# A change to a kernel

A Trainium2 kernel in raw Bass. Each change is traced through the code before it is run; then its result is given, and at the end why.

## The inputs

From the reference program:

~~~python
D_MODEL = 1024
BATCH = 1
SEQ = 512
DEPTH = 2
CHUNK = 64
Q_BLOCK = 128
EPS = 1e-6
SSD_HEAD_DIM = 64
SSD_WIDTH = D_MODEL // 2
SSD_HEADS = SSD_WIDTH // SSD_HEAD_DIM
SSD_GROUPS = 2
SSD_STATE = 64
CONV_WIDTH = 4
XBC_WIDTH = SSD_WIDTH + 2 * SSD_GROUPS * SSD_STATE
POOL_WINDOWS = (2, 4, 8, 16)
POOL_GROUPS = len(POOL_WINDOWS)
POOL_WIDTH = D_MODEL // 4
POOL_GROUP_DIM = POOL_WIDTH // POOL_GROUPS
SB_HEAD_DIM = 64
SB_WIDTH = D_MODEL // 4
SB_HEADS = SB_WIDTH // SB_HEAD_DIM
MIX_WIDTH = SSD_WIDTH + POOL_WIDTH + SB_WIDTH
IN_WIDTH = SSD_WIDTH + XBC_WIDTH + SSD_HEADS + POOL_WIDTH + 3 * SB_WIDTH
PEER_HEADS = 8
PEER_TOPK = 16
N_KEYS = 128
N_EXPERTS = N_KEYS * N_KEYS
PEER_QDIM = 256
PEER_HALF = PEER_QDIM // 2
PEER_BLOCK = 128
kernel_name = "hybrid_ssd_pool_stickbreak_peer"
_drawn_inputs = setup_inputs
def setup_inputs(seed: int = 0):
    key = jax.random.key(seed)
    ks = jax.random.split(key, 22)
    L, D = DEPTH, D_MODEL
    f32 = jnp.float32
    nrm = jax.random.normal
    dt0 = jnp.exp(jax.random.uniform(ks[9], (L, SSD_HEADS), f32,
                                     float(np.log(1e-3)), float(np.log(1e-1))))
    return {
        'x': nrm(ks[0], (BATCH, SEQ, D), f32),
        'c': nrm(ks[1], (BATCH, D), f32),
        'ada_w': nrm(ks[2], (L, D, 6 * D), f32) * (0.5 * D ** -0.5),
        'ada_b': nrm(ks[3], (L, 6 * D), f32) * 0.01,
        'mix_norm_g': 1.0 + 0.05 * nrm(ks[4], (L, D), f32),
        'ffn_norm_g': 1.0 + 0.05 * nrm(ks[5], (L, D), f32),
        'w_in': nrm(ks[6], (L, D, IN_WIDTH), f32) * D ** -0.5,
        'conv_w': nrm(ks[7], (L, CONV_WIDTH, XBC_WIDTH), f32) * CONV_WIDTH ** -0.5,
        'conv_b': nrm(ks[8], (L, XBC_WIDTH), f32) * 0.01,
        'dt_bias': dt0 + jnp.log(-jnp.expm1(-dt0)),
        'a_log': jnp.log(jax.random.uniform(ks[10], (L, SSD_HEADS), f32, 1.0, 16.0)),
        'd_skip': 1.0 + 0.05 * nrm(ks[11], (L, SSD_HEADS), f32),
        'ssd_norm_g': 1.0 + 0.05 * nrm(ks[12], (L, SSD_WIDTH), f32),
        'pool_w': nrm(ks[13], (L, POOL_GROUPS, POOL_GROUP_DIM, POOL_GROUP_DIM), f32) * POOL_GROUP_DIM ** -0.5,
        'pool_scale': 1.0 + 0.1 * nrm(ks[14], (L, POOL_WIDTH), f32),
        'w_out': nrm(ks[15], (L, MIX_WIDTH, D), f32) * MIX_WIDTH ** -0.5,
        'peer_wq': nrm(ks[16], (L, D, PEER_HEADS * PEER_QDIM), f32) * D ** -0.5,
        'peer_keys': nrm(ks[17], (L, PEER_HEADS, 2, N_KEYS, PEER_HALF), f32) * PEER_HALF ** -0.5,
        'peer_u': nrm(ks[18], (L, N_EXPERTS, D), f32) * D ** -0.5,
        'peer_v': nrm(ks[19], (L, N_EXPERTS, D), f32),
        'final_norm_g': 1.0 + 0.05 * nrm(ks[20], (D,), f32),
    }
def setup_inputs(seed=0):
    import zlib
    import numpy as np
    out = dict(_drawn_inputs(seed))
    spreads = {}
    factors = {'conv_b': 3.489}
    for name, (base, spread) in spreads.items():
        noise = np.random.default_rng([zlib.crc32(name.encode()), seed]).standard_normal(out[name].shape)
        drawn = base * np.exp(spread * noise) if base else spread * noise
        out[name] = jnp.asarray(drawn.astype(out[name].dtype))
    for name, factor in factors.items():
        out[name] = (out[name] * factor).astype(out[name].dtype)
    return out
~~~

## The kernel

This version passes the check below. Parts that the changes do not touch are left out, as marked.

~~~python
from contextlib import ExitStack
import concourse.bass as bass
from concourse import mybir
F32 = mybir.dt.float32
F32R = mybir.dt.float32r
U32 = mybir.dt.uint32
ALU = mybir.AluOpType
ACT = mybir.ActivationFunctionType
AX = mybir.AxisListType
P = 128
LAYERS = 2
D = 1024
KT = D // P
T = 512
NT = T // P
EPS = 1e-6
HEADS = 8
# ... lines 18 to 25 left out
N_Q = 16
N_KEYS = 128
OUT0 = N_IN
WQ0 = OUT0 + N_OUT
U0 = WQ0 + N_Q
# ... lines 31 to 34 left out
PAD = 16
PJW = PAD + T
ADA_SETS = 3
ADA_COLS = 2 * D
ADA_GROUPS = ADA_COLS // T
# ... lines 40 to 42 left out
FIRST_ADA = (0, 2, 1, 4, 3, 6, 5, 7)
assert sorted(FIRST_ADA) == list(range(KT))
SEGS = 16
PH = 8
# ... lines 47 to 94 stand in the diff
          ("w_dt", KT * HEADS), ("pool_w", 2 * P)]
PCOL = {}
_c = 0
for _n, _w in PARAMS:
    PCOL[_n] = (_c, _w)
# ... lines 100 to 104 left out
assert [c for n in range(N_Q - 1) for c in chunks_of(n)] == list(range(GAP_ADA, ADA_CHUNKS))
# ... lines 106 to 112 left out
class Steps:
    def __init__(self, eng, sem, settled=None):
        self.eng, self.sem, self.settled, self.n = eng, sem, settled, 0
    def settle(self):
        self.eng.sem_inc(self.settled, 1)
    def mark(self, ins):
        ins.then_inc(self.sem, 1)
        self.n += 1
        return self.n
    def link(self, ins):
        ins.then_inc(self.sem, 1)
        self.n += 1
        self.eng.wait_ge(self.sem, self.n)
def build(nc, xT, cT, final_g, adaw, wst, params, keysT, u_0, u_1, v_0, v_1, g_dram, a_dram, outT):
    u_rows, v_rows = (u_0, u_1), (v_0, v_1)
    ctx = ExitStack()
    with ctx:
        def sb(name, shape, dt=F32, where=ctx):
            return where.enter_context(nc.sbuf_tensor(name, shape, dt))
        def sem(name):
            return ctx.enter_context(nc.semaphore(name))
        ident = sb("ident", [P, P])
        tri_le = sb("tri_le", [P, P])
        tri_ge = sb("tri_ge", [P, P])
# ... lines 137 to 143 stand in the diff
        par = sb("par", [P, NPAR])
# ... lines 145 to 150 stand in the diff
        w_hi = [sb(f"w_hi{s}", [P, KT, P], F32R) for s in range(2)]
        w_lo = [sb(f"w_lo{s}", [P, KT, P], F32R) for s in range(2)]
# ... lines 153 to 184 left out
        h32 = sb("h32", [P, KT, T], where=mixer)
# ... lines 186 to 217 left out
        mixer.close()
        mixed = h32
        router = ExitStack()
        sb("r_pad", [P, N_IN * PJW], where=router)
        sb("r_h32", [P, KT * T], where=router)
        sb("r_nrm", [P, 4 * T], where=router)
# ... lines 224 to 235 stand in the diff
        gcoef = sb("gcoef", [P, UG], where=router)
        router.close()
        r2 = ExitStack()
        i16 = sb("i16", [P, 2, NT, TOPK], U32, where=r2)
        sc2 = sb("sc2", [P, NT, N_KEYS], where=r2)
        cand = sb("cand", [P, PH, TOPK * TOPK], where=r2)
# ... lines 242 to 245 left out
        pick = sb("pick", [P, HK, TOPK], where=r2)
        route = sb("route", [P, 3, HK], where=r2)
        gsum = sb("gsum", [P, 2, PH], where=r2)
        r2.close()
        r3 = ExitStack()
        oneh = [sb(f"oneh{s}", [P, 2, QUAD, P], where=r3) for s in range(2)]
        stage = [sb(f"stage{s}", [P, N_KEYS, GCHUNK], where=r3) for s in range(2)]
# ... lines 253 to 266 stand in the diff
        ada_buf = sb("ada_buf", [P, ADA_SLOTS, ADA_COLS], where=late)
        sb("to_rows", [P, 29728 - 29056], where=late)
        ada_row = [sb(f"ada_row{s}", [P, T], where=late) for s in range(2)]
        late.close()
        def row_place(n):
            return h32[:, 5 + n, :] if n in (1, 2) else ada_row[n % 2][:, :]
        before_att = ExitStack()
        sb("to_zs", [P, 28192], where=before_att)
        pooled = sb("pooled", [P, 2, T], where=before_att)
        dt_part = pooled[:, 0, :]
        before_att.close()
        bank = [ctx.enter_context(nc.psum_tensor(f"bank{i}", [P, T], F32)) for i in range(8)]
# ... lines 279 to 309 left out
        s_dve = sem("dve_steps")
# ... lines 311 to 371 left out
        s_rt = sem("route_ready")
        s_rtt = sem("route_transposed")
        s_idx = sem("route_rows_ready")
        s_oh = sem("one_hots_ready")
        s_gh = sem("gated_one_hots_ready")
        s_hsh = sem("gather_rhs_shifted")
# ... lines 378 to 383 stand in the diff
        s_gm = sem("gate_matrices_done")
        s_gv = sem("gate_matrices_taken")
        s_gst = [sem(f"gates_stored{s}") for s in range(2)]
        s_gin = [sem(f"gates_in{s}") for s in range(2)]
        s_ast = [sem(f"act_stored{s}") for s in range(2)]
        s_ain = [sem(f"act_in{s}") for s in range(2)]
        s_cp = sem("coef_product_ready")
# ... lines 391 to 405 left out
        def _(sp):
            sp.dma_start(cond[:, :], cT).then_inc(s_cin, 16)
            for h in range(2):
                half = slice(h * KT // 2, (h + 1) * KT // 2)
                sp.dma_start(x[:, half, :], xT[:, half, :]).then_inc(s_in[h], 16)
# ... lines 411 to 419 left out
            def load_acts(l, g):
                s = g % 2
                if g >= 2:
                    sp.wait_ge(s_cp, l * N_KEYS + (g - 1) * GROUP)
                for q in range(2):
                    sp.wait_ge(s_ast[q], (l * GROUPS + g + 1) * 16)
# ... lines 426 to 432 left out
            sp.dma_start(par[:, :], params[0]).then_inc(s_par, 16)
            for k in (1, 3, 5):
                sp.dma_start(ada_place(k), adaw[0, k]).then_inc(s_ada0[k], 16)
            load_w(0, 0)
            sp.dma_start(ada_place(7), adaw[0, 7]).then_inc(s_ada0[7], 16)
            load_w(0, 1)
            load_w(0, 2)
            sp.dma_start(fin_g[:, :], final_g).then_inc(s_fgin, 16)
            for l in range(LAYERS):
                for n in range(0 if l > 0 else RAWS, STREAM):
                    if l > 0 and n == RAWS:
                        sp.wait_ge(s_gate, l + 1)
                        sp.dma_start(par[:, :], params[l]).then_inc(s_par, 16)
                    if n == OUT0 + 5:
                        sp.wait_ge(s_ymix, l + 1)
# ... lines 448 to 454 stand in the diff
                    if n == U0 + GATE1 + 12:
                        load_acts(l, 1)
                    if n == U0 + GATE1 + 14:
                        load_gates(l, 1)
                    if EV0 + 6 <= n < STREAM - 2 and (n - EV0 + 2) % GROUP == 0:
# ... lines 460 to 464 left out
            for k in range(KT):
                sp.wait_ge(s_fin, k + 1)
                sp.dma_start(outT[:, k, :], x[:, k, :]).then_inc(s_ret, 16)
            sp.wait_ge(s_ret, KT * 16)
        @block.gpsimd
        def _(pool):
# ... lines 471 to 473 left out
            pool.memset(ident[:, :], 0.0).then_inc(s_const, 1)
            pool.memset(tri_le[:, :], 1.0).then_inc(s_const, 1)
            pool.memset(tri_ge[:, :], 1.0).then_inc(s_const, 1)
# ... lines 477 to 483 stand in the diff
                               base=0, pattern=[[-1, P]], channel_multiplier=1).then_inc(s_const, 1)
            pool.affine_select(out=tri_le[:, :], in_=tri_le[:, :], compare_op=ALU.is_ge, fill=0.0,
                               base=0, pattern=[[1, P]], channel_multiplier=-1).then_inc(s_const, 1)
            pool.affine_select(out=tri_ge[:, :], in_=tri_ge[:, :], compare_op=ALU.is_ge, fill=0.0,
                               base=0, pattern=[[-1, P]], channel_multiplier=1).then_inc(s_const, 1)
            pool.affine_select(out=tri_lt[:, :], in_=tri_lt[:, :], compare_op=ALU.is_gt, fill=0.0,
                               base=0, pattern=[[1, P]], channel_multiplier=-1).then_inc(s_const, 1)
# ... lines 491 to 509 left out
                                   ALU.subtract).then_inc(s_wl, 1)
            def gather(l, k):
# ... lines 512 to 517 stand in the diff
                    in_offset=bass.IndirectOffsetOnAxis(ap=gidx[:, k % UG:k % UG + 1], axis=0)
                ).then_inc(s_g[n % RING], 16)
# ... lines 520 to 537 left out
        def _(act):
# ... lines 539 to 574 left out
            for l in range(LAYERS):
# ... lines 576 to 695 left out
                for n in range(N_Q):
# ... lines 697 to 699 left out
                    nc.scalar.activation(qT[:, s, :], bank[s][:, :], ACT.Copy).then_inc(s_taken, 1)
# ... lines 701 to 706 left out
                for n in range(N_KEYS):
                    for q in quads_of(n):
                        act.wait_ge(s_oh, l * QUADS + q + 1)
                        for t in range(QUAD):
                            oh = oneh[q % OH_SLOTS][:, 1, t, :]
                            ins = nc.scalar.activation(oh, oh, ACT.Copy, scale=idxT[:, 2, q * QUAD + t:q * QUAD + t + 1])
                        ins.then_inc(s_gh, 1)
# ... lines 714 to 717 left out
                    nc.scalar.activation(act_out[:, p % 2, n % 2, :], bank[n % 2][:, 0:TD], ACT.Gelu).then_inc(s_taken, 1)
                    if n == 1:
# ... lines 720 to 741 stand in the diff
                        e = slice(part * STORE_KEYS, (part + 1) * STORE_KEYS)
                        act.wait_ge(s_gv, l * QUADS + (c + 1) * CHUNK_QUADS + 2)
                        act.dma_start(g_dram[c][:, e, :].rearrange("p e t -> p (e t)"),
                                      stage[c % 2][:, e, :].rearrange("p e t -> p (e t)")).then_inc(s_gst[c % 2], 16)
                    if n >= N_KEYS - 2:
                        b = n - (N_KEYS - 2)
                        act.wait_ge(s_cp, l * N_KEYS + b + 1)
                        nc.scalar.activation(c_hi[:, b, :], coef[:, b, :], ACT.Copy).then_inc(s_chi, 1)
                act.wait_ge(s_gd, l * GATHERS + UG)
                nc.scalar.activation(gcoef[:, :], gact[:, :], ACT.Gelu).then_inc(s_ga, 1)
                for b in range(N_KEYS):
                    if b + 2 < N_KEYS:
                        act.wait_ge(s_cp, l * N_KEYS + b + 3)
                        nc.scalar.activation(c_hi[:, (b + 2) % GROUP, :], coef[:, b % 2, :], ACT.Copy).then_inc(s_chi, 1)
# ... lines 756 to 764 left out
        def _(pe):
            mm = nc.tensor.matmul
# ... lines 767 to 806 left out
            for l in range(LAYERS):
# ... lines 808 to 1109 left out
                def u_tile(n, s):
                    project(l, U0 + n, s, tokens=slice(TG, T))
                def route_rows(tt):
                    pe.wait_ge(s_rt, l * (NT - 1) + tt)
# ... lines 1114 to 1119 stand in the diff
                if l == 0:
                    modulation(1, 1, 4)
                    modulation(1, 2, 4)
                else:
# ... lines 1124 to 1130 stand in the diff
                        u_tile(i * 2 + j, j)
# ... lines 1132 to 1137 stand in the diff
                            u_tile(i * 2 + j, j)
# ... lines 1139 to 1146 stand in the diff
                            pe.wait_ge(s_gh, l * QUADS + u + 1 + i * per)
                            pe.wait_ge(s_gv, l * QUADS + u + 1 + i * per)
                            for t in range(QUAD):
# ... lines 1150 to 1155 stand in the diff
                def v_block(b, j, first=False, final=False):
                    pe.wait_ge(s_wh, l * STREAM + b + (EV0 + 1))
                    pe.wait_ge(s_wl, l * STREAM + b + (EV0 + 1))
                    pe.wait_ge(s_coef, l * N_KEYS + b + 1)
                    for k in (2, 3, 4, 5, 6, 7, 0, 1) if first else range(KT):
                        if first and k < 2:
                            pe.wait_ge(s_taken, l * TAKEN + TAKEN + 1 + k)
                        for w, c in ((w_hi, c_hi), (w_hi, c_lo), (w_lo, c_hi)):
                            last = mm(bank[k][:, TG:T], w[j % 2][:, k, :], c[:, j, :],
                                      start=(first and w is w_hi and c is c_hi), stop=(final and w is w_lo))
# ... lines 1166 to 1172 stand in the diff
                pe.wait_ge(s_gv, l * QUADS + QUADS + 2)
                if l == 0:
                    pe.wait_ge(s_modr, 1)
                for j in range(GROUP):
                    v_block(j, j, first=(j == 0))
# ... lines 1178 to 1186 left out
        def _(dve):
# ... lines 1188 to 1207 left out
            def modulated(l, which):
# ... lines 1209 to 1213 left out
                for k in range(KT):
                    dve.wait_ge(s_hh, l * HI_PARTS + (which * (KT + 4) + k + 1))
                    v.scalar_tensor_tensor(hL[:, k, :], h32[:, k, :], mod[:, 3 * which, k:k + 1],
                                           hH[:, k, :].bitcast(F32), ALU.add, ALU.subtract).then_inc(s_rhs, 1)
# ... lines 1218 to 1220 left out
            for j, p0, w in ((0, 0, 2), (0, 64, 4), (1, 0, 8), (1, 64, 16)):
                ins = v.tensor_scalar(inv_count[p0:p0 + 64, j, :], inv_count[p0:p0 + 64, j, :], float(w), None, ALU.min)
            ins.then_inc(s_const, 1)
            dve.wait_ge(s_const, 12)
# ... lines 1225 to 1230 stand in the diff
            for l in range(LAYERS):
                dve.wait_ge(s_par, (l + 1) * 16)
                v.memset(pj[:, 0:CONVS, 0:PAD], 0.0)
                v.memset(pj[:, XP0:XP0 + 2, 0:PAD], 0.0)
# ... lines 1235 to 1241 left out
                sums = bank[4] if l == 0 else mod_raw
# ... lines 1243 to 1249 left out
                for k in range(KT):
                    ins = v.tensor_scalar(h32[:, k, :], h32[:, k, :], mod[:, 0, k:k + 1], None, ALU.add)
                ins.then_inc(s_h32, 1)
                q = lambda n: tiny[:, n, :]
                def conv(j):
                    dve.wait_ge(s_taken, l * TAKEN + (XS0 + j + 3))
                    src = lambda w: pj[:, XS0 + j, PAD - 3 + w:PJW - 3 + w]
# ... lines 1257 to 1325 left out
                def scan_matrix(tt):
# ... lines 1327 to 1330 left out
                    for g in range(2):
                        dve.wait_ge(s_exp, l * 8 + tt * 2 + g + 1)
                        v.tensor_tensor(smat[:, g, :].rearrange("p (h c) -> p h c", h=4),
                                        seg[:, g, :].rearrange("p (h c) -> p h c", h=4),
                                        cbm[:, g, tt, :].unsqueeze(1).broadcast_to([P, 4, P]), ALU.mult).then_inc(s_sm, 1)
                def scan_taken(tt):
                    dve.wait_ge(s_y, l * NT + tt + 1)
                    if tt < NT - 1:
                        for g in range(2):
# ... lines 1340 to 1342 left out
                            if tt == 0:
                                ins = v.tensor_copy(st, gain)
                            else:
                                total = tiny[r, 13, tt * HEADS + 4 * g:tt * HEADS + 4 * g + 4].unsqueeze(2).broadcast_to([64, 4, HD])
                                link(v.tensor_tensor(st, st, total, ALU.mult))
                                ins = v.tensor_tensor(st, st, gain, ALU.add)
                            if g == 1:
                                ins.then_inc(s_st, 1)
                    if tt == 0:
                        v.tensor_copy(y_tok[:, tt, :], bank[3][:, :]).then_inc(s_yv, 1)
                    else:
                        for g in range(2):
                            c = slice(g * 256, (g + 1) * 256)
                            ins = v.tensor_tensor(heads(y_tok[:, tt, c]), heads(bank[4 + g][:, c]),
                                                  by_head(9, tt)[:, 4 * g:4 * g + 4, :], ALU.mult)
                        link(ins)
                        v.tensor_tensor(y_tok[:, tt, :], y_tok[:, tt, :], bank[3][:, :], ALU.add).then_inc(s_yv, 1)
                def zs_from(h, places, rows):
                    for i in rows:
# ... lines 1362 to 1367 stand in the diff
                    if n == 5:
                        time_step_log()
# ... lines 1370 to 1385 left out
                    if n == 13:
                        dve.wait_ge(s_pm, l + 1)
                        for j in range(2):
                            ins = v.tensor_scalar(mixed[:, 4 + j, :], bank[2 + 4 * j][:, :], pcol("pool_scale")[:, j:j + 1], None, ALU.mult)
                        ins.then_inc(s_pmv, 1)
# ... lines 1391 to 1406 left out
                    if n == 9:
                        dve.wait_ge(s_taken, l * TAKEN + (XP0 + 1 + 3))
                        link(v.tensor_tensor(pool_a[:, :, 1:], xp[:, :, 1:], xp[:, :, :PJW - 1], ALU.add))
# ... lines 1410 to 1421 stand in the diff
                    dve.wait_ge(s_yt, l * 4 + j + 1)
                    v.scalar_tensor_tensor(xbc[:, j, :], xbc[:, j, :], pcol("d_skip")[:, j:j + 1],
                                           bank[Y_BANK[j]][:, :], ALU.mult, ALU.add).then_inc(s_ydv, 1)
                dve.wait_ge(s_zsi, l + 1)
                dve.wait_ge(s_ydv, l * 4 + 4)
                for j in range(4):
                    v.tensor_tensor(xbc[:, j, :], xbc[:, j, :], pj[:, Z0 + j, PAD:PJW], ALU.mult).then_inc(s_ygv, 1)
# ... lines 1429 to 1432 left out
                def att_keep(h):
# ... lines 1434 to 1436 left out
                    for i in range(NT):
                        ins = v.tensor_tensor(lk[:, O4[i]:O4[i] + P], lk[:, O4[i]:O4[i] + P], tri_lt[:, :], ALU.mult)
                    ins.then_inc(s_nlk, 1)
                def att_arg(h):
                    w = arg[h % 2]
                    dve.wait_ge(s_cum, l * 4 + h + 1)
                    for i in range(NT):
                        b, o = ATT_BANK[h % 2][i]
                        ins = v.tensor_tensor(w[:, O4[i]:O4[i] + W4[i]], zs[h][:, O4[i]:O4[i] + W4[i]],
                                              bank[b][:, o:o + W4[i]], ALU.subtract)
                    link(ins)
                    for i in range(NT):
                        ins = v.tensor_scalar(w[:, O4[i]:O4[i] + P], w[:, O4[i]:O4[i] + P], 0.0, None, ALU.min)
                    ins.then_inc(s_arg, 1)
                def att_masked(h):
                    w = arg[h % 2]
                    dve.wait_ge(s_w, l * 4 + h + 1)
                    for i in range(NT):
                        ins = v.tensor_tensor(w[:, O4[i]:O4[i] + P], w[:, O4[i]:O4[i] + P], tri_lt[:, :], ALU.mult)
# ... lines 1456 to 1543 left out
                lo(l, WQ0)
                lo(l, WQ0 + 1)
# ... lines 1546 to 1553 stand in the diff
                rest = (sc2[:, :, :], cand2[:, 0:2, :].rearrange("p h (a b) -> p (h a) b", a=2))
                def index_rows(n):
# ... lines 1556 to 1558 left out
                for n in range(N_Q + 1):
                    first = second = 0
                    if n < N_Q - 1:
                        lo(l, WQ0 + n + 3)
                    if n < N_Q:
                        dve.wait_ge(s_sc, l * N_Q + n + 3)
                        steps.settle()
                        first = mark(each(lambda tt: v.max(topv[:, tt, n, 0:8], scored(n, tt))))
                    if n >= 2:
                        dve.wait_ge(s_dve, listed)
                        first = mark(index_rows(n - 2))
# ... lines 1570 to 1573 left out
                    if n < N_Q:
                        dve.wait_ge(s_dve, first)
# ... lines 1576 to 1585 left out
                link(index_rows(N_Q - 1))
                steps.settle()
# ... lines 1588 to 1603 stand in the diff
                    n = l * QUADS + q
                    if n >= OH_SLOTS:
                        dve.wait_ge(s_gm, n - OH_SLOTS + 1)
                    full = [P, 2, QUAD, P]
                    v.tensor_tensor(oneh[q % OH_SLOTS][:, :, :, :], iota[:, :].unsqueeze(1).unsqueeze(1).broadcast_to(full),
                                    idxT[:, 0:2, q * QUAD:(q + 1) * QUAD].unsqueeze(3).broadcast_to(full),
                                    ALU.is_equal).then_inc(s_oh, 1)
# ... lines 1611 to 1613 left out
                for tt in range(NT):
# ... lines 1615 to 1636 left out
                    for a in range(2):
                        pk = pick[:, :, :]
                        pk4 = pick[:, :, :].rearrange("p (h k) j -> p h k j", h=PH)
                        link(v.tensor_tensor(pk, pos_at[:, a, :].unsqueeze(2).broadcast_to([P, HK, TOPK]),
                                             iota[:, 0:TOPK].unsqueeze(1).broadcast_to([P, HK, TOPK]), ALU.is_equal))
                        link(v.tensor_tensor(pk4, pk4, rows_at[:, :, a, :].unsqueeze(2).broadcast_to(full), ALU.mult))
                        if a == 0 and tt >= 2:
                            dve.wait_ge(s_rtt, l * (NT - 1) + tt - 1)
                        link(v.reduce_sum(route[:, a, :], pk, AX.X))
# ... lines 1646 to 1678 stand in the diff
                    if n == GATE0 - 1:
# ... lines 1680 to 1691 stand in the diff
                k = 0
                for b in range(N_KEYS):
# ... lines 1694 to 1706 left out
                for k in range(KT):
# ... lines 1708 to 1711 left out
                    v.scalar_tensor_tensor(x[:, k, :], bank[k][:, :], mod[:, 5, k:k + 1], x[:, k, :],
                                           ALU.mult, ALU.add).then_inc(s_x, 1)
# ... lines 1714 to 1723 left out
def kernel(**inputs):
# ... lines 1725 to 1769 left out
        "u_0": a["peer_u"][0], "u_1": a["peer_u"][1], "v_0": a["peer_v"][0], "v_1": a["peer_v"][1],
    }
# ... lines 1772 to 1778 stand in the diff
    r = run_bass_kernel_spmd(nc, [arrays], core_ids=[0])
    got = r.results[0]["outT"]
    return got.transpose(2, 1, 0).reshape(1, T, D)
~~~

## The check

Each version is built for the chip and then run in the instruction-level simulator with its race detector on. The run must end, and the outputs must be finite and agree with the reference within bounds. A version can fail by a data race, a semaphore race, a deadlock, NaN or inf, wrong values, a read of memory that it has not written, or a refusal by the build. The simulator fills memory that was never written with NaN and refuses most reads of bytes that still belong to an earlier tile.

## Change 1, to the kernel above

~~~diff
--- before.py
+++ after.py
@@ -47,48 +47,53 @@
 TOPK = 16
 HK = PH * TOPK
 assert HK == P
-TG = P
+EXTRA = 16
+TG = P + EXTRA
 TD = T - TG
 RAWS = 3
 GROUP = 4
 GROUPS = N_KEYS // GROUP
 GCHUNK = 64
-GCHUNKS = TD // GCHUNK
+GSTORED = 4
+GLAST = TD - 5 * GCHUNK
 QUAD = 4
 QUADS = TD // QUAD
 CHUNK_QUADS = GCHUNK // QUAD
+assert GLAST % QUAD == 0 and 0 < GLAST <= GCHUNK
 PICK_TILES = 10
 GATE0 = 44
-GATE1 = 108
+GATE1 = 106
 GATE_LOOP = 8
 OH_SLOTS = 4
 POOL_LO0 = U0 + 2
-POOL_LO1 = U0 + NT * PICK_TILES + 2
+GATHER0 = 37
+POOL_LO1 = U0 + GATHER0 + 2
 def quads_of(n):
     if not GATE0 <= n < GATE1:
         return []
     i = n - GATE0
     first = i // 2 * 3 + i % 2
-    return [first] if i % 2 == 0 else [first, first + 1]
+    return [q for q in ([first] if i % 2 == 0 else [first, first + 1]) if q < QUADS]
 assert [q for n in range(N_KEYS) for q in quads_of(n)] == list(range(QUADS))
 STORES = 4
 STORE_KEYS = N_KEYS // STORES
 def stores_of(n):
-    return [(c, part) for c in range(GCHUNKS) for part in range(STORES)
+    return [(c, part) for c in range(GSTORED) for part in range(STORES)
             if (c + 1) * CHUNK_QUADS - 1 in quads_of(n - part)]
-assert sum(len(stores_of(n)) for n in range(N_KEYS)) == GCHUNKS * STORES
+assert sum(len(stores_of(n)) for n in range(N_KEYS)) == GSTORED * STORES
 RING = 5
-UG = HK
+UG = HK + EXTRA
 GATHERS = 2 * UG
-PICKED = NT * PICK_TILES
 U_GATHERS = [0] * N_KEYS
-for _n in range(PICKED, GATE1):
-    U_GATHERS[_n] = 1 if _n < GATE0 or len(quads_of(_n + 1)) == 2 and _n % GATE_LOOP else 2
-for _n in range(GATE1, N_KEYS):
-    U_GATHERS[_n] = 1
-U_GATHERS[PICKED] += UG - sum(U_GATHERS)
-assert sum(U_GATHERS) == UG
-V_GATHERS = [0] + [2 if _b in (2, 4) else 1 for _b in range(1, N_KEYS - 1)] + [0]
+for _n in range(GATHER0, GATE0):
+    U_GATHERS[_n] = 2
+for _n in range(GATE0, GATE1):
+    U_GATHERS[_n] = 2 if len(quads_of(_n + 1)) < 2 or _n % GATE_LOOP == 0 else 1
+for _n in range(GATE1, N_KEYS - 1):
+    U_GATHERS[_n] = 2 if _n % 3 == 2 else 1
+U_GATHERS[GATHER0] += UG - sum(U_GATHERS)
+assert sum(U_GATHERS) == UG and U_GATHERS[N_KEYS - 1] == 0, sum(U_GATHERS)
+V_GATHERS = [0] + [2 if _b % 7 == 2 else 1 for _b in range(1, N_KEYS - 1)] + [0]
 assert sum(V_GATHERS) == UG
 PARAMS = [("ada_b", 48), ("g_mix", KT), ("g_ffn", KT), ("conv_w", 24), ("conv_b", 6), ("ssd_g", 4),
           ("pool_scale", 2), ("d_skip", 4), ("dt_bias", HEADS), ("a_log", HEADS),
@@ -137,7 +142,10 @@
         tri_lt = sb("tri_lt", [P, P])
         ones = sb("ones", [P, P])
         iota = sb("iota", [P, P])
-        inv_count = sb("inv_count", [P, 2, T])
+        inv_count = sb("inv_count", [P, 2, PAD])
+        htok2 = sb("htok2", [P, D])
+        slot_of = sb("slot_of", [P, PH])
+        token_of = sb("token_of", [P, EXTRA])
         x = sb("x", [P, KT, T])
         cond = sb("cond", [P, KT])
         fin_g = sb("fin_g", [P, KT])
@@ -145,6 +153,10 @@
         mod = sb("mod", [P, 6, KT])
         mod_raw = sb("mod_raw", [P, 6 * KT])
         gs = sb("gs", [P, 2, KT])
+        over_h = ExitStack()
+        vacc = sb("vacc", [P, D], where=over_h)
+        vacc2 = sb("vacc2", [P, D], where=over_h)
+        over_h.close()
         hH = sb("hH", [P, KT, T], F32R)
         hL = sb("hL", [P, KT, T], F32R)
         w_raw = sb("w_raw", [P, RAWS, D])
@@ -224,12 +236,14 @@
         keys = sb("keys", [P, SEGS, N_KEYS], where=router)
         qT = sb("qT", [P, 2, T], where=router)
         idxT = sb("idxT", [P, 3, TD], where=router)
-        sb("r_idx", [P, 3 * TG], where=router)
+        spread = sb("spread", [P, P], where=router)
+        sb("r_idx", [P, 3 * TG - P], where=router)
         topv = sb("topv", [P, NT, SEGS, TOPK], where=router)
         topi = sb("topi", [P, NT, SEGS, TOPK], where=router)
         act_out = sb("act_out", [P, 2, 2, TD], where=router)
         ring = sb("ring", [P, RING, D], where=router)
         htok = sb("htok", [P, D], where=router)
+        coef = htok[:, 0:2 * TD].rearrange("p (s t) -> p s t", s=2)
         gidx = sb("gidx", [P, UG], U32, where=router)
         ggate = sb("ggate", [P, UG], where=router)
         gact = sb("gact", [P, UG], where=router)
@@ -253,14 +267,13 @@
         sb("r3_idx", [P, 20256 - 18432], where=r3)
         oneh += [sb(f"oneh{s}", [P, 2, QUAD, P], where=r3) for s in range(2, OH_SLOTS)]
         r3.close()
+        last_gates = stage[1][:, :, :].rearrange("p e t -> p (e t)")[:, 0:N_KEYS * GLAST].rearrange("p (e t) -> p e t", e=N_KEYS)
         ex = ExitStack()
-        gates = [sb(f"gates{s}", [P, GCHUNKS, GROUP, GCHUNK], where=ex) for s in range(2)]
+        gates = [sb(f"gates{s}", [P, GSTORED, GROUP, GCHUNK], where=ex) for s in range(2)]
+        sb("ex_to_last", [P, 16384 - 2048], where=ex)
         act_in = [sb(f"act_in{s}", [P, 2, 2, TD], where=ex) for s in range(2)]
         c_hi = sb("c_hi", [P, GROUP, TD], F32R, where=ex)
         c_lo = sb("c_lo", [P, GROUP, TD], F32R, where=ex)
-        sb("ex_to_nrm", [P, 13600 - 9216], where=ex)
-        vacc = sb("vacc", [P, D], where=ex)
-        coef = sb("coef", [P, 2, TD], where=ex)
         ex.close()
         late = ExitStack()
         sb("late_pad", [P, 22912], where=late)
@@ -378,6 +391,9 @@
         s_htr = sem("gather_rhs_transposed")
         s_htv = sem("gather_rhs_ready")
         s_gidx = sem("gather_rows_known")
+        s_xtr = sem("extra_rows_spread")
+        s_gidx2 = sem("extra_gather_rows_known")
+        s_htr2 = sem("extra_gather_rhs_spread")
         s_g = [sem(f"gathered{s}") for s in range(RING)]
         s_gd = sem("gathered_used")
         s_ga = sem("gather_gelu_ready")
@@ -448,7 +464,8 @@
                         sp.dma_start(keys[:, :, :], keysT[l]).then_inc(s_keys, 16)
                     if n == U0 + GATE1 + 8:
                         for s in range(2):
-                            sp.wait_ge(s_gst[s], (l + 1) * (GCHUNKS // 2) * STORES * 16)
+                            sp.wait_ge(s_gst[s], (l + 1) * (GSTORED // 2) * STORES * 16)
+                        sp.wait_ge(s_gv, (l + 1) * QUADS + 2)
                         load_acts(l, 0)
                     if n == U0 + GATE1 + 10:
                         load_gates(l, 0)
@@ -477,7 +494,7 @@
             pool.memset(tri_lt[:, :], 1.0).then_inc(s_const, 1)
             pool.iota(iota[:, :], pattern=[[1, P]], base=0, channel_multiplier=0,
                       allow_small_or_imprecise_dtypes=True).then_inc(s_const, 1)
-            pool.iota(inv_count[:, :, :], pattern=[[0, 2], [1, T]], base=1, channel_multiplier=0,
+            pool.iota(inv_count[:, :, :], pattern=[[0, 2], [1, PAD]], base=1, channel_multiplier=0,
                       allow_small_or_imprecise_dtypes=True).then_inc(s_const, 1)
             pool.wait_ge(s_const, 7)
             pool.affine_select(out=ident[:, :], in_=ident[:, :], compare_op=ALU.not_equal, fill=1.0,
@@ -512,6 +529,8 @@
                 n = l * GATHERS + k
                 if n >= RING:
                     pool.wait_ge(s_gd, n - RING + 1)
+                if k == HK:
+                    pool.wait_ge(s_gidx2, l + 1)
                 rows = u_rows[l] if k < UG else v_rows[l]
                 pool.indirect_dma_start(
                     out=ring[:, n % RING, :], out_offset=None, in_=rows[:, :],
@@ -720,22 +739,28 @@
                         act.wait_ge(s_htr, l + 1)
                         for h in range(2):
                             nc.scalar.activation(htok[:, h * T:(h + 1) * T], bank[6 + h][:, :], ACT.Copy).then_inc(s_htv, 1)
+                    if n == 2 * PICK_TILES + 1:
+                        act.wait_ge(s_htr2, l + 1)
+                        for h in range(2):
+                            nc.scalar.activation(htok2[:, h * T:(h + 1) * T], bank[6 + h][:, :], ACT.Copy).then_inc(s_htv, 1)
                     tt, m = n // PICK_TILES, n % PICK_TILES
                     if tt < NT and m == (6 if tt == 0 else 4):
                         act.wait_ge(s_shift, l * NT + tt + 1)
                         nc.scalar.activation(bestv[:, :, :], bestv[:, :, :], ACT.Exp).then_inc(s_gexp, 1)
                     if 2 <= tt <= NT and m == 1:
                         act.wait_ge(s_rtt, l * (NT - 1) + tt - 1)
-                        nc.scalar.activation(idxT[:, :, (tt - 2) * P:(tt - 1) * P],
-                                             bank[2][:, 0:3 * P].rearrange("p (a b) -> p a b", a=3),
+                        t0 = EXTRA if tt == 2 else 0
+                        nc.scalar.activation(idxT[:, :, (tt - 2) * P - EXTRA + t0:(tt - 1) * P - EXTRA],
+                                             bank[2][:, 0:3 * P].rearrange("p (a b) -> p a b", a=3)[:, :, t0:P],
                                              ACT.Copy).then_inc(s_idx, 1)
                     for q in quads_of(n):
                         c, i = q // CHUNK_QUADS, q % CHUNK_QUADS
-                        if i == 0 and l * GCHUNKS + c >= 2:
-                            act.wait_ge(s_gst[c % 2], (l * (GCHUNKS // 2) + c // 2) * STORES * 16)
+                        if i == 0 and c >= 2:
+                            act.wait_ge(s_gst[c % 2], (l * (GSTORED // 2) + c // 2) * STORES * 16)
+                        home = stage[c % 2] if c <= GSTORED else last_gates
                         act.wait_ge(s_gm, l * QUADS + q + 1)
                         nc.scalar.activation(
-                            stage[c % 2][:, :, i * QUAD:(i + 1) * QUAD].rearrange("p e t -> p t e"),
+                            home[:, :, i * QUAD:(i + 1) * QUAD].rearrange("p e t -> p t e"),
                             bank[2 + q % 2][:, :].rearrange("p (t e) -> p t e", t=QUAD),
                             ACT.Copy).then_inc(s_gv, 1)
                     for c, part in stores_of(n):
@@ -1114,6 +1139,17 @@
                     for a in range(3):
                         last = nc.tensor.transpose(bank[2][:, a * P:(a + 1) * P], route[:, a, :], ident[:, :])
                     last.then_inc(s_rtt, 1)
+                def extra_rhs():
+                    pe.wait_ge(s_htv, l * 4 + 2)
+                    for k in range(KT):
+                        last = mm(bank[6 + k // 4][:, k % 4 * P:(k % 4 + 1) * P],
+                                  htok2[:, k * P:(k + 1) * P], ident[:, :],
+                                  start=True, stop=True)
+                    last.then_inc(s_htr2, 1)
+                def extra_rows():
+                    pe.wait_ge(s_rt, l * (NT - 1) + 1)
+                    mm(bank[3][:, 0:3 * HK], spread[0:32, :],
+                       route[0:32, :, :].rearrange("p a j -> p (a j)"), start=True, stop=True).then_inc(s_xtr, 1)
                 u_tile(0, 0)
                 scores(N_Q - 1, 1)
                 u_tile(1, 1)
@@ -1124,7 +1160,7 @@
                     pe.wait_ge(s_arg, l * 4 + 4)
                 pe.wait_ge(s_hsh, l + 1)
                 for k in range(KT):
-                    last = nc.tensor.transpose(bank[6 + k // 4][:, k % 4 * P:(k % 4 + 1) * P], h32[:, k, 0:TG], ident[:, :])
+                    last = nc.tensor.transpose(bank[6 + k // 4][:, k % 4 * P:(k % 4 + 1) * P], h32[:, k, 0:P], ident[:, :])
                 last.then_inc(s_htr, 1)
                 with pe.Fori(1, PICK_TILES) as i:
                     for j in range(2):
@@ -1132,6 +1168,9 @@
                 for tt in range(2, NT + 1):
                     u_tile(tt * PICK_TILES, 0)
                     u_tile(tt * PICK_TILES + 1, 1)
+                    if tt == 2:
+                        extra_rhs()
+                        extra_rows()
                     route_rows(tt - 1)
                     with pe.Fori(tt * PICK_TILES // 2 + 1, (tt + 1) * PICK_TILES // 2 if tt < NT else GATE0 // 2) as i:
                         for j in range(2):
@@ -1139,8 +1178,8 @@
                 pe.wait_ge(s_idx, l * (NT - 1) + NT - 1)
                 steps.settle()
                 per = GATE_LOOP // 2 * 3
-                with pe.Fori(0, (GATE1 - GATE0) // GATE_LOOP) as i:
-                    for j in range(GATE_LOOP):
+                def gate_tiles(i, tiles):
+                    for j in range(tiles):
                         u_tile(i * GATE_LOOP + (GATE0 + j), j % 2)
                         for u in quads_of(GATE0 + j):
                             pe.wait_ge(s_oh, l * QUADS + u + 1 + i * per)
@@ -1150,6 +1189,19 @@
                                 last = mm(bank[2 + u % 2][:, t * P:(t + 1) * P], oneh[u % OH_SLOTS][:, 0, t, :],
                                           oneh[u % OH_SLOTS][:, 1, t, :], start=True, stop=True)
                             last.then_inc(s_gm, 1)
+                loops = (GATE1 - GATE0) // GATE_LOOP
+                with pe.Fori(0, loops) as i:
+                    gate_tiles(i, GATE_LOOP)
+                for n in range(GATE0 + loops * GATE_LOOP, GATE1):
+                    u_tile(n, n % 2)
+                    for u in quads_of(n):
+                        pe.wait_ge(s_oh, l * QUADS + u + 1)
+                        pe.wait_ge(s_gh, l * QUADS + u + 1)
+                        pe.wait_ge(s_gv, l * QUADS + u + 1)
+                        for t in range(QUAD):
+                            last = mm(bank[2 + u % 2][:, t * P:(t + 1) * P], oneh[u % OH_SLOTS][:, 0, t, :],
+                                      oneh[u % OH_SLOTS][:, 1, t, :], start=True, stop=True)
+                        last.then_inc(s_gm, 1)
                 with pe.Fori(GATE1 // 2, N_KEYS // 2) as i:
                     for j in range(2):
                         u_tile(i * 2 + j, j)
@@ -1166,7 +1218,8 @@
                         if final:
                             if k == 0:
                                 pe.wait_ge(s_gd, (l + 1) * GATHERS)
-                            last = nc.tensor.transpose(bank[k][:, 0:TG], vacc[:, k * P:(k + 1) * P], ident[:, :])
+                            nc.tensor.transpose(bank[k][:, 0:P], vacc[:, k * P:(k + 1) * P], ident[:, :])
+                            last = mm(bank[k][:, P:TG], vacc2[:, k * P:(k + 1) * P], token_of[:, :], start=True, stop=True)
                             if k < KT - 1:
                                 last.then_inc(s_out, 1)
                     last.then_inc(s_tile, 1)
@@ -1225,6 +1278,8 @@
             v.reciprocal(inv_count[:, :, :], inv_count[:, :, :]).then_inc(s_const, 1)
             dve.wait_ge(s_const, 13)
             v.reduce_sum(dt_sum, ident[:, :].rearrange("p (j r) -> p r j", j=4)[:, 0:HEADS, :], AX.X).then_inc(s_const, 1)
+            v.reduce_sum(slot_of[:, :], ident[:, :].rearrange("p (s j) -> p s j", s=PH), AX.X)
+            v.reduce_sum(token_of[:, :], ident[:, :].rearrange("p (s j) -> p j s", s=PH), AX.X)
             v.memset(eps_x, D * EPS).then_inc(s_const, 1)
             v.memset(eps_y, 2 * P * EPS).then_inc(s_const, 1)
             v.memset(tiny[:, 15, 0:1], 0.0).then_inc(s_gate, 1)
@@ -1362,6 +1417,10 @@
                         b, o = places[i]
                         ins = v.tensor_scalar(zs[h][:, O4[i]:O4[i] + W4[i]], bank[b][:, o:o + W4[i]], HD ** -0.5, None, ALU.mult)
                     return ins
+                def averaged(p0, j, src):
+                    r = slice(p0, p0 + 64)
+                    v.tensor_tensor(pooled[r, j, 0:PAD], src[r, j, PAD:2 * PAD], inv_count[r, j, :], ALU.mult)
+                    return v.tensor_scalar(pooled[r, j, PAD:], src[r, j, 2 * PAD:], inv_count[r, j, PAD - 1:PAD], None, ALU.mult)
                 for n in range(N_IN):
                     if n == 4:
                         time_step_exp()
@@ -1410,12 +1469,12 @@
                         link(v.tensor_tensor(pool_b[:, :, 3:], pool_a[:, :, 3:], pool_a[:, :, 1:PJW - 2], ALU.add))
                     if n == 10:
                         for p0, j, src in ((0, 0, pool_a), (64, 0, pool_b)):
-                            v.tensor_tensor(pooled[p0:p0 + 64, j, :], src[p0:p0 + 64, j, PAD:], inv_count[p0:p0 + 64, j, :], ALU.mult)
+                            averaged(p0, j, src)
                         link(v.tensor_tensor(pool_c[:, 1, 7:], pool_b[:, 1, 7:], pool_b[:, 1, 3:PJW - 4], ALU.add))
                     if n == 11:
                         link(v.tensor_tensor(pool_a[:, 1, 15:], pool_c[:, 1, 15:], pool_c[:, 1, 7:PJW - 8], ALU.add))
                         for p0, j, src in ((0, 1, pool_c), (64, 1, pool_a)):
-                            ins = v.tensor_tensor(pooled[p0:p0 + 64, j, :], src[p0:p0 + 64, j, PAD:], inv_count[p0:p0 + 64, j, :], ALU.mult)
+                            ins = averaged(p0, j, src)
                         link(ins)
                         v.tensor_tensor(pooled[:, :, :], pooled[:, :, :], xp[:, :, PAD:], ALU.subtract).then_inc(s_pool, 1)
                 for j in range(4):
@@ -1546,8 +1605,12 @@
                 normed(2 * l + 1)
                 modulated(l, 1)
                 dve.wait_ge(s_rhs, l * RHS_PARTS + RHS_PARTS)
-                v.tensor_tensor(h32[:, :, 0:TG], h32[:, :, 0:TG], mod[:, 3, :].unsqueeze(2).broadcast_to([P, KT, TG]),
-                                ALU.add).then_inc(s_hsh, 1)
+                link(v.tensor_tensor(h32[:, :, 0:TG], h32[:, :, 0:TG], mod[:, 3, :].unsqueeze(2).broadcast_to([P, KT, TG]),
+                                     ALU.add))
+                v.tensor_copy(spread[:, :].rearrange("p (s j) -> p s j", s=PH),
+                              ident[:, 0:EXTRA].unsqueeze(1).broadcast_to([P, PH, EXTRA]))
+                v.tensor_copy(htok2[:, :].rearrange("p (k s j) -> p k s j", k=KT, s=PH),
+                              h32[:, :, P:TG].unsqueeze(2).broadcast_to([P, KT, PH, EXTRA])).then_inc(s_hsh, 1)
                 each = lambda f: [f(tt) for tt in range(NT)][-1]
                 mark = steps.mark
                 scored = lambda n, tt: bank[2 + n % 2][:, tt * P:(tt + 1) * P]
@@ -1588,16 +1651,18 @@
                 def gather_u(k):
                     n = l * GATHERS + k
                     dve.wait_ge(s_g[n % RING], (n // RING + 1) * 16)
-                    v.tensor_tensor_reduce(ring[:, n % RING, :], ring[:, n % RING, :], htok[:, :], 1.0, 0.0,
+                    rhs = htok if k < HK else htok2
+                    v.tensor_tensor_reduce(ring[:, n % RING, :], ring[:, n % RING, :], rhs[:, :], 1.0, 0.0,
                                            ALU.mult, ALU.add, gact[:, k:k + 1]).then_inc(s_gd, 1)
                 def gather_v(k):
                     n = l * GATHERS + UG + k
                     dve.wait_ge(s_g[n % RING], (n // RING + 1) * 16)
-                    if k == 0:
-                        ins = v.tensor_scalar(vacc[:, :], ring[:, n % RING, :], gcoef[:, 0:1], None, ALU.mult)
+                    acc = vacc if k < HK else vacc2
+                    if k in (0, HK):
+                        ins = v.tensor_scalar(acc[:, :], ring[:, n % RING, :], gcoef[:, k:k + 1], None, ALU.mult)
                     else:
                         dve.wait_ge(s_gd, n)
-                        ins = v.scalar_tensor_tensor(vacc[:, :], ring[:, n % RING, :], gcoef[:, k:k + 1], vacc[:, :],
+                        ins = v.scalar_tensor_tensor(acc[:, :], ring[:, n % RING, :], gcoef[:, k:k + 1], acc[:, :],
                                                      ALU.mult, ALU.add)
                     ins.then_inc(s_gd, 1)
                 def one_hots(q):
@@ -1646,33 +1711,50 @@
                     dve.wait_ge(s_gexp, l * NT + tt + 1)
                     link(v.reduce_sum(gsum[:, 0, :], bestv[:, :, :], AX.X))
                     link(v.reciprocal(gsum[:, 1, :], gsum[:, 0, :]))
-                    gate = ggate[:, :] if tt == 0 else route[:, 2, :]
+                    gate = ggate[:, 0:HK] if tt == 0 else route[:, 2, :]
                     ins = v.tensor_tensor(gate.rearrange("p (h k) -> p h k", h=PH), bestv[:, :, :],
                                           gsum[:, 1, :].unsqueeze(2).broadcast_to([P, PH, TOPK]), ALU.mult)
                     if tt == 0:
-                        v.scalar_tensor_tensor(gidx[:, :], route[:, 0, :], float(N_KEYS), route[:, 1, :],
+                        v.scalar_tensor_tensor(gidx[:, 0:HK], route[:, 0, :], float(N_KEYS), route[:, 1, :],
                                                ALU.mult, ALU.add).then_inc(s_gidx, 1)
                     else:
                         ins.then_inc(s_rt, 1)
                     if tt == 0:
                         dve.wait_ge(s_gidx, l + 1)
+                def extra_gathers():
+                    dve.wait_ge(s_xtr, l + 1)
+                    own = pick[:, 0:3 * PH, :]
+                    sums = pick[:, 3 * PH:3 * PH + 3, :]
+                    link(v.tensor_tensor(own.rearrange("p (a s) r -> p a s r", a=3),
+                                         bank[3][:, 0:3 * HK].rearrange("p (a s r) -> p a s r", a=3, s=PH),
+                                         slot_of[:, :].unsqueeze(1).unsqueeze(3).broadcast_to([P, 3, PH, EXTRA]), ALU.mult))
+                    link(v.reduce_sum(sums, own.rearrange("p (a s) r -> p a r s", a=3), AX.X))
+                    v.tensor_copy(ggate[:, HK:UG], sums[:, 2, :])
+                    v.scalar_tensor_tensor(gidx[:, HK:UG], sums[:, 0, :], float(N_KEYS), sums[:, 1, :],
+                                           ALU.mult, ALU.add).then_inc(s_gidx2, 1)
                 def coefs(b):
                     g, j = b // GROUP, b % GROUP
                     s = g % 2
                     if j == 0:
                         dve.wait_ge(s_gin[s], (l * (GROUPS // 2) + g // 2 + 1) * 16)
                         dve.wait_ge(s_ain[s], (l * (GROUPS // 2) + g // 2 + 1) * 16)
-                    v.tensor_tensor(coef[:, b % 2, :].rearrange("p (c t) -> p c t", c=GCHUNKS),
-                                    act_in[s][:, j // 2, j % 2, :].rearrange("p (c t) -> p c t", c=GCHUNKS),
-                                    gates[s][:, :, j, :], ALU.mult).then_inc(s_cp, 1)
+                    act = act_in[s][:, j // 2, j % 2, :]
+                    cut = (GSTORED * GCHUNK, (GSTORED + 1) * GCHUNK)
+                    v.tensor_tensor(coef[:, b % 2, 0:cut[0]].rearrange("p (c t) -> p c t", c=GSTORED),
+                                    act[:, 0:cut[0]].rearrange("p (c t) -> p c t", c=GSTORED),
+                                    gates[s][:, :, j, :], ALU.mult)
+                    v.tensor_tensor(coef[:, b % 2, cut[0]:cut[1]], act[:, cut[0]:cut[1]], stage[0][:, b, :], ALU.mult)
+                    v.tensor_tensor(coef[:, b % 2, cut[1]:TD], act[:, cut[1]:TD], last_gates[:, b, :],
+                                    ALU.mult).then_inc(s_cp, 1)
                 def coef_low(b):
                     dve.wait_ge(s_chi, l * N_KEYS + b + 1)
                     v.tensor_tensor(c_lo[:, b % GROUP, :], coef[:, b % 2, :], c_hi[:, b % GROUP, :].bitcast(F32),
                                     ALU.subtract).then_inc(s_coef, 1)
                 k = 0
-                dve.wait_ge(s_htv, 2 * l + 2)
+                extra_gathers()
+                dve.wait_ge(s_htv, 4 * l + 4)
                 dve.wait_ge(s_wl, l * STREAM + POOL_LO1)
-                for n in range(NT * PICK_TILES, N_KEYS):
+                for n in range(GATHER0, N_KEYS):
                     for _ in range(U_GATHERS[n]):
                         gather_u(k)
                         k += 1
@@ -1680,12 +1762,14 @@
                         dve.wait_ge(s_idx, l * (NT - 1) + NT - 1)
                     for q in quads_of(n + 1):
                         one_hots(q)
+                    if n == N_KEYS - 2:
+                        dve.wait_ge(s_gv, (l + 1) * QUADS + 2)
                     if n >= N_KEYS - 2:
                         coefs(n - (N_KEYS - 2))
                     lo(l, U0 + n + 2)
                     if n >= N_KEYS - 2:
                         coef_low(n - (N_KEYS - 2))
-                    if l == 0 and n == NT * PICK_TILES:
+                    if l == 0 and n == GATHER0:
                         dve.wait_ge(s_adam, 2 * ADA_SETS)
                         v.tensor_copy(mod_raw[:, :], bank[4][:, 0:6 * KT]).then_inc(s_modr, 1)
                 assert k == UG
@@ -1772,7 +1856,7 @@
     arrays = {k: np.ascontiguousarray(v) for k, v in arrays.items()}
     nc = bacc.Bacc("TRN2", target_bir_lowering=False, num_devices=1)
     aps = [nc.dram_tensor(k, v.shape, F32, kind="ExternalInput").ap() for k, v in arrays.items()]
-    g_dram = nc.dram_tensor("gate_matrices", (GCHUNKS, P, N_KEYS, GCHUNK), F32).ap()
+    g_dram = nc.dram_tensor("gate_matrices", (GSTORED, P, N_KEYS, GCHUNK), F32).ap()
     a_dram = nc.dram_tensor("activations", (N_KEYS // 2, P, 2, TD), F32).ap()
     out = nc.dram_tensor("outT", (P, KT, T), F32, kind="ExternalOutput").ap()
     build(nc, *aps, g_dram, a_dram, out)
~~~

### Trace

1. The diff in order.
- Constants: `TG` 144, `TD` 368, `GLAST` 48, `QUADS` 92, `GATE1` 106, `GATHER0` 37, `UG` 144, `GATHERS` 288.
- Persistent SBUF: `inv_count` shrinks to 16 columns; `htok2`, `slot_of`, `token_of` are added; `vacc` and `vacc2` alias the start of `hH`.
- Router region: `spread` is added and `coef` aliases `htok`. `last_gates` aliases `stage[1]`; `gates` and the `ex` layout are resized.
- Semaphores `s_xtr`, `s_gidx2`, `s_htr2`. SP, Pool and ACT get new waits, plus the `htok2` copy and shifted `idxT` columns.
- PE: `extra_rhs` (banks 6, 7), `extra_rows` (bank 3), a split gate loop and one extra final matmul.
- DVE: `averaged`, `spread`/`htok2` copies, `extra_gathers`, three-part `coefs`. `g_dram` has 4 chunks.

2. Build-time counts. Tiles 44..105 form 31 pairs, so 93 quads, and the filter drops 92, leaving 0..91. `U_GATHERS`: 37..43 give 14. Odd tiles 45..105 give 62. Even tiles 44..104 give 31 plus 8 (48, 56, ..., 104), so 39. Tiles 106..126 give 21+7=28. The sum is 143, and tile 37 becomes 3, making 144. V: 126 plus 18 (2, 9, ..., 121) is 144. Stored chunks end at quads 15, 31, 47, 63, all found. The asserts hold.

3. Region offsets, in floats from the region start. `N_IN` is 2304/128=18, so `r_pad` is 9504, then `h32` to 13600, `nrm` to 15648, `keys` to 17696, `qT` to 18720. `idxT` ends at 19824, `spread` at 19952, `r_idx` at 20256, exactly where `oneh2` starts. `topi` ends at 22304, `act_out` at 23776, `ring` at 28896, `htok` at 29920, and the four `UG` arrays at 30496, the old end. `late` still ends at 30752.

4. Space. The printed persistent tensors come to 21872 floats, 87488 bytes; with 123008 for the region that is 210496, against about 212992 usable. Lines 153 to 184 are left out, so the total cannot be formed. Growth is 1024+24-992 = 56 floats, 224 bytes. No refusal follows.

5. Does the V phase overwrite gates that are never stored? `stage[0]` is 2048..10240 and `stage[1]` 10240..18432. `last_gates` uses 128*48=6144, ending at 16384. `gates` occupies 0..2048, `act_in` 16384..19328, `c_hi` to 20800, `c_lo` to 22272. Chunks 4 and 5 survive by exact adjacency. `gates` lies on `oneh[0]` and `oneh[1]`, and SP now waits `s_gv >= (l + 1) * QUADS + 2` first. ACT increments that after `s_gm`, so the one-hot and `idxT` reads are over.

6. Stage reuse. Chunk 4 starts at q=64 and waits `s_gst[0] >= (2l+2)*64`, all of chunk 2. Chunk 5 starts at q=80, tile 97, and waits for chunk 3 on `s_gst[1]`. Its 12 quads fill 48 columns. In layer 1 chunks 0 and 1 have no wait, but SP waited for all stores of layer 0 before loading the gates on which that layer's end depends. `coefs` at n=126 follows a DVE wait on `s_gv`, so ACT's writes to both stages are visible.

7. PE gate loop. 62//8=7 trips cover tiles 44..99, 12 quads each. Twelve is a multiple of 4 and of 2, so slots and banks repeat. The remainder starts at tile 100, i=56, q=84=7*12. Last is tile 105, q=91. `Fori(53, 64)` takes 106 onward. No gap or repeat.

8. DVE starts at tile 37 instead of 40: is a low part made twice? `POOL_LO1` becomes U0+39, DVE's first is `lo(l, U0 + 37 + 2)`, and DVE first waits `s_wl >= l * STREAM + POOL_LO1`. Pool's loop is left out, but its bound constant moves by the same three. One-hots start at n=43, with the `s_idx` wait at `GATE0 - 1`.

9. Extra right-hand side. `htok2[p, k*128+s*16+j] = h32[p,k,128+j]`, copied after `link` on the shift. The matmul with `ident` gives row (s,j), column d, the wanted transpose. PE waits `s_htv >= 4l+2`, so ACT has emptied banks 6 and 7. ACT at n=21 waits `s_htr2`, which PE posts after tile 21 needing nothing from ACT's later work. ACT then rewrites `htok2` after PE's reads. DVE waits `4l+4`, matching four increments a layer.

10. Extra rows. `route[0:32]` holds tile 1's rows once `s_rt` is 3l+1. `spread[p,s*16+j]` is 1 where p==j, and rows 16..31 are zero, so bank 3 row (s,j) is route row j. `slot_of` keeps slot s; the reduction over s gives 16 picks of head s. Operands are [128,3,8,16] with one PSUM input, and both dependent operations are behind `link`. DVE rewrites `route` at tt=2 only after `s_rtt`, raised by transposes behind `extra_rows` in PE's queue; the Trainium skill states that matmuls complete in program order.

11. Bank 3 conflict? Earlier score reads precede `s_rt` on DVE. The next writer is quad 1, waiting `s_oh >= l*QUADS+2`, issued by DVE after `extra_gathers`. Closed. `spread` is untouched meanwhile: `idxT` stops at 19824 and `stage` at 18432. It is written after `modulated(l,1)`, when the output projection has been consumed.

12. Gathers. At `k == HK` Pool waits `s_gidx2 >= l+1`; DVE posts it before its first `gather_u`, so no cycle exists. V gathers index `k % UG`, 0..143. `vacc2` begins at k=128 with `tensor_scalar`, and later terms wait `s_gd >= n`.

13. `coef` over `htok`: can `coefs(0)` overwrite it during U gathers? `U_GATHERS[127]` is 0, and at n=126 the gathers precede `coefs`. All are on DVE, and its `s_g` waits for the last gathers cover the `htok` reads, since Pool issues each gather only after `s_gd` shows the one `RING` earlier used. The three writes are disjoint (256, 64, 48), and `s_cp` is on the last.

14. `vacc` over `hH`: is the last U tile still reading it? `gather_v(0)` needs `gcoef`. ACT writes that after its n loop, where it has taken tile 127, and raises `s_ga`. DVE's wait on it is in left-out lines; `gcoef` already required it. The next `hH` writes follow `x`, which follows the final PE reads.

15. Final bank k. The V accumulation stops, then the transpose fills 0:128 and the start matmul fills 128:144. The Trainium skill's page on PSUM says `first_mm` clears the bank's bits, not its data, and nothing accumulates there afterwards. `token_of[p,j]` is 1 where p%16==j, so the eight head slots are summed.

16. `idxT` columns: tt=2 writes 0:112 from source 16:128, tt=3 112:240, tt=4 240:368. Full and disjoint.

17. Pooling. The first 16 columns use the table; the other 496 use entry 15, 1/min(16,w)=1/w. Lengths agree, 528-32=496. Windows do not exceed 16, so the values match.

18. No fault was found. The riskiest access is `vacc` over `hH`, closed by ACT's taking of tile 127 before `gcoef`; next is DVE's late read of `stage`, closed by the `s_gv` wait at n=126. What remains is left-out code and the tight space total. The forecast is a pass.

Verdict before the run: it passes the check (chance of passing: 84 in 100).

### Result

The version passed the check. It also gave the right result on a Trainium2 chip.

## Why change 1 passed

A near version failed with a data race:

~~~text
RaceCondition: Single-core race (core 0)
WRITE(route) without proper synchronization with prior op READ(route) which is PE instruction #2074, but this WRITE is only synchronized with PE instructions through #2073.
Prior Instruction I-11716 :  PE Matmult out=[dt.float32@bank3_set:[[512, 128], [1, 384]]] in=[dt.float32@route_set:[[384, 32], [1, 384]], dt.float32@spread_set:[[128, 32], [1, 128]]] start_tensor_calc=True stop_tensor_calc=True tile_size=(32, 128) tile_position=(0, 0)  update:S[extra_rows_spread]++1
[cut]
~~~

From that version to this one:

~~~diff
--- before.py
+++ after.py
@@ -1148,4 +1148,5 @@
                     last.then_inc(s_htr2, 1)
                 def extra_rows():
+                    pe.wait_ge(s_rt, l * (NT - 1) + 1)
                     mm(bank[3][:, 0:3 * HK], spread[0:32, :],
                        route[0:32, :, :].rearrange("p a j -> p (a j)"), start=True, stop=True).then_inc(s_xtr, 1)
@@ -1170,7 +1171,6 @@
                     if tt == 2:
                         extra_rhs()
+                        extra_rows()
                     route_rows(tt - 1)
-                    if tt == 2:
-                        extra_rows()
                     with pe.Fori(tt * PICK_TILES // 2 + 1, (tt + 1) * PICK_TILES // 2 if tt < NT else GATE0 // 2) as i:
                         for j in range(2):
~~~

The place that could most easily break is the new PE read of `route` in `extra_rows`. DVE rewrites `route[:, a, :]` at `tt` = 2, and its only printed guard is `dve.wait_ge(s_rtt, l * (NT - 1) + tt - 1)`. That semaphore is raised by the last transpose of `route_rows(1)`. Here `extra_rows()` comes before `route_rows(tt - 1)`, so its matmul is older than the transpose that DVE waits for. The Trainium skill states that matmuls start and complete in program order, so `s_rtt` also covers this read.

In the near version `extra_rows()` followed `route_rows(tt - 1)`. The message shows the result: the write is synchronized with PE through #2073, while the unprotected read is #2074, the matmul that updates `extra_rows_spread`. The printed part of the message, which is cut, does not name the writer's instruction; it is likely the `reduce_sum` into `route` at `tt` = 2. DVE's wait on `s_xtr` could not help, since `extra_gathers()` is issued after all the picks.

Moving the call forward would lose the wait on `s_rt` that `route_rows` had supplied. The line `pe.wait_ge(s_rt, l * (NT - 1) + 1)` inside `extra_rows` restores it, so the matmul reads finished rows of tile 1.

The deciding rule comes from the code and the skill's matmul order, and the message agrees.

The trace in hindsight. The forecast was right. Step 10 decided it: it placed the transposes behind `extra_rows` in PE's queue and tied DVE's rewrite at `tt` = 2 to `s_rtt`. Recounted: 143 plus 1 U gathers, 144 V gathers, region ends 30496 and 30752, 7 trips of 12 quads up to 84, and growth of 56 floats. Step 18 named `vacc` over `hH` as riskiest, whereas the near run broke on `route`. Steps 4, 8 and 14 rested partly on left-out lines: the space total, Pool's loop bound, and DVE's wait for `gcoef`. The passing run settles the space doubt and shows no race reported on the other two; the chip run also gave the right result.

To carry over. When a new PE matmul reads a buffer that another engine rewrites behind an existing PE semaphore, check that the matmul is issued before the PE instruction that raises it, and that it still waits for the buffer's producer.
